# A change to a kernel

A Trainium2 kernel in raw Bass. Each change is traced through the code before it is run; then its result is given, and at the end why.

## The inputs

From the reference program:

~~~python
D_MODEL = 1024
BATCH = 1
SEQ = 1024
DEPTH = 1
HEAD_DIM = 64
A_HEADS = 8
B_HEADS = 8
IDX_HEADS = 8
IDX_DIM = 64
DILATED_PATTERNS = ((128, 1), (512, 4), (2048, 16))
TOPK_MAX = 256
D_A = A_HEADS * HEAD_DIM
D_B = B_HEADS * HEAD_DIM
D_FF = ((8 * D_MODEL + 767) // 768) * 256
ROPE_THETA = 10000.0
RMS_EPS = 1e-6
BLOCK = 128
ATTN_SCALE = HEAD_DIM ** -0.5
IDX_SCALE = (IDX_DIM ** -0.5) * (IDX_HEADS ** -0.5)
IN_SPLITS = (D_A, D_A, D_A, D_B, HEAD_DIM, HEAD_DIM, IDX_HEADS * IDX_DIM, IDX_DIM, IDX_HEADS, D_MODEL, D_MODEL)
IN_OFFSETS = tuple(int(o) for o in np.cumsum(IN_SPLITS)[:-1])
D_IN = int(sum(IN_SPLITS))
MLA_HEADS = 4
MLA_NOPE = 128
MLA_ROPE = 64
MLA_V = 128
Q_LORA = D_MODEL // 4
KV_LORA = D_MODEL // 8
MLA_QK = MLA_NOPE + MLA_ROPE
MLA_WIDTH = MLA_HEADS * MLA_V
DIFF_HEADS = 4
DIFF_D = 64
DIFF_V = 2 * DIFF_D
DIFF_QK_WIDTH = DIFF_HEADS * 2 * DIFF_D
DIFF_WIDTH = DIFF_HEADS * DIFF_V
MIX_WIDTH = MLA_WIDTH + DIFF_WIDTH
D_FF_2 = 4 * D_MODEL
def setup_inputs(seed=0):
    out = dict(first_inputs(seed))
    for name, value in second_inputs(seed + 1).items():
        if name != "x":
            out[name + "_2"] = value
    return out
def setup_inputs(seed=0):
    import zlib
    import numpy as np
    out = dict(_drawn_inputs(seed))
    spreads = {}
    factors = {'norm_mix': 4.861,
     'norm_ffn': 2.951,
     'attn_norm_w_2': 2.816,
     'q_a_norm_w_2': 8.0,
     'kv_a_norm_w_2': 8.0,
     'mla_q_norm_w_2': 8.0,
     'mla_k_norm_w_2': 8.0,
     'diff_q_norm_w_2': 5.674,
     'diff_k_norm_w_2': 6.226,
     'diff_out_norm_w_2': 41.178,
     'mlp_norm_w_2': 9.195}
    for name, (base, spread) in spreads.items():
        noise = np.random.default_rng([zlib.crc32(name.encode()), seed]).standard_normal(out[name].shape)
        drawn = base * np.exp(spread * noise) if base else spread * noise
        out[name] = __import__('jax').numpy.asarray(drawn.astype(out[name].dtype))
    for name, factor in factors.items():
        out[name] = (out[name] * factor).astype(out[name].dtype)
    return out
~~~

## The kernel

This version passes the check below. Parts that the changes do not touch are left out, as marked.

~~~python
from contextlib import ExitStack
import math
import numpy as np
import concourse.bass as bass
from concourse import mybir
F32 = mybir.dt.float32
F32R = mybir.dt.float32r
I32 = mybir.dt.int32
ACT = mybir.ActivationFunctionType
ALU = mybir.AluOpType
AX = mybir.AxisListType
P = 128
T = 1024
D = 1024
QT = T // P
DC = D // P
HALF = 512
# ... lines 18 to 36 left out
def shape_constants():
# ... lines 38 to 53 left out
    blocks = np.kron(np.eye(2), np.ones((64, 64))).astype(f)
# ... lines 55 to 58 left out
        self.sem, self.known, self.count = sem, known, 0
    def mark(self, *key, by=1):
        self.count += by
        self.known[key] = self.count
        return self.sem, by
    def at(self, *key):
        return self.sem, self.known.get(key, 1) if self.known is not None else 1
# ... lines 66 to 75 left out
def _emit(nc, ctx, known, a):
    base0 = (nc.sbuf_base + 63) // 64 * 64
    def at(name, offset, shape, dt=F32):
        return nc.alloc_sbuf_tensor_at(name, shape, dt, offset=base0 + offset)
# ... lines 80 to 87 left out
    ident = at("ident_sb", M0 + 4096, [P, P])
    ones = at("ones_sb", M0 + 4608, [P, P])
    blocks = at("blocks_sb", M0 + 5120, [P, P])
# ... lines 91 to 101 left out
    flip, spare = at("flip", M0 + 7232, [P, QT], I32), at("spare", M0 + 7264, [P, QT])
# ... lines 103 to 189 left out
    crow = [at(f"c{r}", G1 + (56 + 4 * r) * K, [P, T]) for r in range(2)]
# ... lines 191 to 200 left out
    FINISH = {"mlp1": (0, 3, 1, 2), "mlp2": (2, 1, 0, 3)}
# ... lines 202 to 217 left out
    op_t24 = {m: at(f"op_t24_{m}", o + 4 * K, [P, T]) for m, o in ops_at.items()}
    end_even, end_t24, end_t3 = at("end_even", M0, [P, T]), at("end_t24", R0 + 8 * K, [P, T]), at("end_t3", R0 + 6 * K, [P, HALF])
    big = [ctx.enter_context(nc.psum_tensor(f"big{s}", [P, T], F32)) for s in range(2)]
    tbank = [ctx.enter_context(nc.psum_tensor(f"tbank{s}", [P, HALF], F32)) for s in range(2)]
# ... lines 222 to 229 left out
        return next(g for g, (p0, p1) in enumerate(PARTS) if p0 <= pos < p1)
# ... lines 231 to 236 left out
    op_spill = dram("op_spill", [2 * DC, P, 7 * HALF])
# ... lines 238 to 242 left out
    s_rel = sig("big_released")
    s_arel = sig("big_read_act")
    s_tb, s_te = sig("tbank_done"), sig("tbank_read")
# ... lines 246 to 284 left out
    s_ar, s_dr = sig("product_read_act"), sig("product_read_dve")
    s_fn, s_si = sig("act_formed"), sig("silu_done")
# ... lines 287 to 290 left out
    s_dsum, s_dhi, s_dlo = sig("down_weight_sum"), sig("down_weight_hi"), sig("down_weight_lo")
# ... lines 292 to 329 left out
    OUT_OF = {"mlp1": "out", "mlp2": "out2"}
# ... lines 331 to 347 left out
    S = []
# ... lines 349 to 363 left out
        stage = "lin" if name == "va0" else "rope"
# ... lines 365 to 404 left out
    def weave(points):
        if woven and points:
            woven[0][2] -= min(points, woven[0][2])
            if woven[0][2] == 0:
                stage, name, _, after = woven.pop(0)
# ... lines 410 to 426 left out
    def attend(units, filler, late, before=None):
# ... lines 428 to 452 left out
        for n, (s, ti) in enumerate(units):
# ... lines 454 to 478 left out
        for part in range(2):
# ... lines 480 to 506 left out
    for tiles, after in zip(batches[1:], ranks[1:]):
# ... lines 508 to 550 left out
    early = {8 * h + 6: [("dnorm", "dk", h + 1)] for h in range(3)}
    filler[24] = [("krope", "kr", ("tables", "b2"))]
    early[24] = [("cnorm", "cq0")]
# ... lines 554 to 570 left out
    early, late = {}, {}
    late[2] = [("dsq", "do", 2)]
    early[4] = [("donorm", 2)]
    late[4] = [("dsq", "do", 3)]
    early[6] = [("donorm", 3)]
# ... lines 576 to 601 left out
        if stage in ("rope", "lin"):
            return x[0]
        if stage in ("kiwi", "kbvb", "uqr"):
# ... lines 605 to 609 left out
        if stage in ("up", "mh", "out"):
# ... lines 611 to 619 left out
    def n_jobs(stage):
        return D_FF // P if stage == "mlp1" else D_FF2 // P // 2
    def n_sets(stage):
        return (D_FF if stage == "mlp1" else D_FF2) // (2 * P)
    def job_rows(stage, job):
        n = 2 * FINISH[stage].index(job)
        return n, n + 1
    def windows(stage):
# ... lines 628 to 637 stand in the diff
        first = i == 0 or windows(stage)[i - 1][3] < t
        return t + 1 if first and t + 1 < n_sets(stage) else None
    def last_reader(stage, s):
        return max(i for i, (_, s0, s1, _) in enumerate(windows(stage)) if s0 <= s < s1)
# ... lines 642 to 645 left out
    LAST_ACT = 5
    def d_slot_free(stage, i, pos):
        NJ = n_jobs(stage)
        if i == 0:
            done = s_st.base(stage) + 7 * (NJ - 1)
            return [s_al.at(stage, NJ - 1, S3)] if pos == 4 else [(s_st.sem, done + max(pos, 4))]
# ... lines 652 to 673 left out
    def slot_free(stage, q, n):
        if n:
            return s_st.sem, s_st.base(stage) + 7 * (n - 1) + q + 1
        w = last_outs(stage)
        return s_big.at("w", w[0]) if q < 2 else (s_big.at("w", w[1]) if q < 4 else s_big.at("ss", "ffn" if stage == "mlp1" else "mlp2"))
    def step_of(s):
        kind, c, g, _ = s
# ... lines 681 to 715 left out
    def score_key(s, ti, part=-1):
        return ("sc", *s, ti, part % len(parts_of_row(s, ti)))
    def final_score(s):
        return score_key(s, 0 if s[0] in "ab" else 1)
    def tgroups(st):
        last = st["tiles"][1] if st["causal"] else QT - 1
# ... lines 722 to 762 left out
        if key in ("ffn", "mlp2"):
# ... lines 764 to 775 left out
    def x_banks(j):
        if j % 3 == 2:
            return [big[pair[("xin", j)]][:, HALF * h:HALF * h + HALF] for h in range(2)]
        return [b[:, :] for b in (tbank, obank)[j % 3]]
    begun = {tuple(x) for stage, *x in S if stage == "begin"}
    def weights_at(stage, x):
        if stage == "begin":
# ... lines 783 to 788 stand in the diff
    def _(pe):
        tn, on, pn = [0], [0], [0]
        holder, used, turn = [None, None], [0, 0], [0]
        job = {}
# ... lines 793 to 795 left out
        def take(key, by):
            b = 1 - job["bank"] if job and job["bank"] is not None else (0 if used[0] <= used[1] else 1)
            if holder[b] is not None:
                last, reader = holder[b]
                pe.wait_ge(*reader.at(*last))
            holder[b] = (key, by)
# ... lines 802 to 813 stand in the diff
            ins = passes(big[pair[job["key"]]], job["m"], w % 2, job["terms"], job["done"], min(job["done"] + n, total))
            job["done"] = min(job["done"] + n, total)
            if job["done"] == total:
                ins.then_inc(*s_big.mark(*job["key"]))
                s_big.known[("w", w)] = s_big.count
                finished(job["bank"])
                job["bank"] = None
# ... lines 821 to 831 left out
        def weight_job(name, key, m, terms, by=s_rel, end=True):
            if job and job["name"] == name:
                weave(len(job["terms"]))
# ... lines 835 to 840 stand in the diff
            finished(pair[key])
            if end:
# ... lines 843 to 845 left out
        def full_product(key, by, terms, ready=None):
            out = take(key, by)
# ... lines 848 to 858 left out
        def to_tokens(name, src, r0, m, ready, per_bank):
            pe.wait_ge(*ready)
            for b in range(QT // per_bank):
                if tn[0] >= 2:
                    pe.wait_ge(s_te.sem, tn[0] - 1)
# ... lines 864 to 877 left out
        for stage, *x in S:
# ... lines 879 to 935 left out
            elif stage == "v_t":
                name, = x
                src = vf if name[0] == "v" else (dvf if name[0] == "d" else mvf[int(name[2])])
# ... lines 939 to 944 stand in the diff
                pe.wait_ge(*s_stk[c % 2].at(c))
                pe.wait_ge(*s_il.at("k"))
# ... lines 947 to 952 stand in the diff
                            ne = min(n0 + HALF, n1)
                            for q, k in enumerate((kih, kil)):
                                ins = pe.matmul(out[:, n0:ne], qst[c % 2][hh][:, P * i:P * i + P], k[:, n0:ne], start=q == 0, stop=q == 1)
# ... lines 956 to 960 left out
                weight_job(name, (name,), P, chunk_terms(g1h, g1l), by=s_arel)
            elif stage == "sc":
# ... lines 963 to 968 stand in the diff
                    "d": lambda: (s_hn.at("dq", c), s_hn.at("dk", c)),
                    "m": lambda: (s_mlo.at(c), s_mlq.at("q", c), s_mlk.at("kr", c)),
# ... lines 971 to 977 stand in the diff
                            o = HALF * at_ + n0 - k0
                            terms = st["maps"](lane)[m]
# ... lines 980 to 984 left out
            elif stage in ("pt", "pv"):
                s, part = x if stage == "pv" else (x[0], None)
                st = step_of(s)
                kind, c = s[0], s[1]
                once(("v", kind, c), s_te.at("t", {"a": f"va{c}", "b": "vb", "d": f"dv{c}", "m": f"mv{c}"}[kind],
                                             0 if kind == "b" else 1))
                groups = tgroups(st)
                n = nstep[s]
# ... lines 993 to 998 stand in the diff
                        pe.wait_ge(s_te.sem, tn[0] - 1)
                    for n_, kt in enumerate(groups[t]):
                        for ti in range(2):
                            o = P * (2 * n_ + ti)
                            ins = pe.transpose(tbank[tn[0] % 2][:, o:o + P], st["prob"][0][n % 2][:, ti, P * kt:P * kt + P],
                                               ident[:, :])
                    ins.then_inc(*s_tb.mark(s, t))
                    tn[0] += 1
                def product(t):
                    if t == 0 and on[0] >= 2:
                        pe.wait_ge(s_oe.sem, on[0] - 1)
                    pe.wait_ge(*s_te.at(s, t))
# ... lines 1011 to 1044 left out
                else:
# ... lines 1046 to 1049 left out
                        weave()
                    s_ptu.known[("end", s)] = s_ptu.count
# ... lines 1052 to 1057 stand in the diff
                                           HALF * half), end=part == "b")
            elif stage == "out":
# ... lines 1060 to 1066 left out
            elif stage in BLOCKED:
                one = stage == "mlp1"
                out_stage, key, NJ = OUT_OF[stage], "ffn" if one else "mlp2", n_jobs(stage)
                ah, al, _ = a_ops[last_outs(stage)[1] % 2]
                st0 = s_st.loop(stage, total=7 * NJ)
                al0, ar0, dr0 = s_al.base(stage), s_ar.base(stage), s_dr.base(stage)
                p0 = 0 if used[0] <= used[1] else 1
                banks = [tbank[0][:, :], tbank[1][:, :], obank[0][:, :], obank[1][:, :], big[p0][:, 0:HALF], big[p0][:, HALF:T], big[1 - p0][:, 0:HALF]]
                def block_product(q, at_job):
                    pe.wait_ge(s_al.sem, at_job(7, al0 + q + 1))
# ... lines 1077 to 1080 left out
                    ins.then_inc(s_st.sem, 1)
                def out_transposed(j):
                    pe.wait_ge(*s_rel.at(stage, j))
                    if j >= 2:
                        pe.wait_ge(*s_rel.at("yout", j - 2))
                    for i in range(QT):
                        ins = pe.transpose((tbank, obank)[j % 2][i // 4][:, P * (i % 4):P * (i % 4) + P], xres[:, j, P * i:P * i + P], ident[:, :])
                    ins.then_inc(*s_big.mark("yout", j))
# ... lines 1089 to 1094 stand in the diff
                    if q == 6:
                        last, reader = holder[1 - p0]
                        pe.wait_ge(*reader.at(*last))
                    block_product(q, lambda m, c: c)
# ... lines 1099 to 1104 stand in the diff
                            pe.wait_ge(s_ar.sem, i * 2 + (ar0 + q - 1))
                        else:
                            pe.wait_ge(s_dr.sem, i * 7 + (dr0 - 7 + READ_AT[q]))
                        block_product(q, lambda m, c: i * m + c)
                pair[(stage, "p0")] = 1 - p0
                plan = windows(stage)
                def down_product(i, pos):
# ... lines 1112 to 1117 stand in the diff
                        pe.wait_ge(*s_drd.at(stage, i, ADDED_BEFORE[pos]))
                    elif bank_before(stage, i) is not None:
                        pe.wait_ge(*s_drd.at(stage, bank_before(stage, i), BANK_FREE[pos]))
                    elif bank_set(stage, i):
                        pe.wait_ge(*s_dr.at(stage, NJ - 1, "c21"))
                    elif pos < 2:
                        pe.wait_ge(*s_ar.at(stage, NJ - 1, pos))
                    else:
                        pe.wait_ge(*s_dr.at(stage, NJ - 1, "p3" if pos == 2 else "c11"))
# ... lines 1127 to 1138 left out
                if one:
                    for b in range(2):
                        holder[b] = ((stage, "banks"), s_drd)
                        finished(b)
                else:
                    for j in job_rows(stage, plan[-1][0]):
# ... lines 1145 to 1150 stand in the diff
            elif stage == "donorm":
                h, = x
# ... lines 1153 to 1170 left out
    def _(act):
        tn, pn, rn = [0], [0], [0]
# ... lines 1173 to 1180 left out
        def norm(key, j, xj, ready, gain, dest, free=(), scale=1.0):
# ... lines 1182 to 1191 left out
        def weight_hi(stage, q, n):
            ah, _, az = a_ops[last_outs(stage)[1] % 2]
# ... lines 1194 to 1200 left out
            act.activation(ah[q][:, :], az[q][:, :] if src is None else src, ACT.Copy).then_inc(*s_ah.mark(stage, q, n))
        def read_bank(key, dest, width, free=()):
# ... lines 1203 to 1210 left out
        def root(key, mean, dest, free=(), final=None):
            final = dest if final is None else final
# ... lines 1213 to 1247 left out
        for stage, *x in S:
# ... lines 1249 to 1334 left out
            elif stage in ("pt", "pv"):
                s, part = x if stage == "pv" else (x[0], None)
# ... lines 1337 to 1370 left out
            elif stage in blocked_outs:
# ... lines 1372 to 1383 left out
                if j < 4:
                    act.wait_ge(*s_rel.at(stage, j))
# ... lines 1386 to 1391 left out
                else:
# ... lines 1393 to 1399 left out
                    act.wait_ge(*s_rel.at(stage, j))
# ... lines 1401 to 1411 left out
            elif stage in BLOCKED:
                one = stage == "mlp1"
                out_stage, NJ = OUT_OF[stage], n_jobs(stage)
# ... lines 1415 to 1418 left out
                plan = windows(stage)
                def read(m, q, dest, scale=1.0):
                    act.wait_ge(s_st.sem, st0 + 7 * m + q + 1)
                    act.activation(dest, tbank[q][:, :], ACT.Copy, scale=scale).then_inc(*s_ar.mark(stage, m, q))
                def square_act(m, r):
                    act.wait_ge(*s_fn.at(stage, m, r))
                    act.activation(crow[r][:, :], crow[r][:, :], ACT.Square).then_inc(*s_si.mark(stage, m, r))
                def down_hi(i, pos):
                    _, d0, d1, _ = plan[i]
# ... lines 1428 to 1435 left out
                    act.activation(d_hi[slot][:, 0:n, :], d_sum[slot][:, 0:n, :] if src is None else src,
# ... lines 1437 to 1440 left out
                    act.activation(set_h[b][g][:, :, :], set_z[b][g][:, :, :], ACT.Copy).then_inc(*s_seth.mark(stage, at_set, g))
                def exit_row(j):
# ... lines 1443 to 1448 stand in the diff
                        weight_hi(stage, A11, m + 1)
                        if not one:
                            square_act(m - 1, 1)
                        weight_hi(stage, S1, m + 1)
                    elif m and not one:
                        square_act(m - 1, 1)
                    if m:
                        act.wait_ge(*s_fn.at(stage, m - 1, 1))
# ... lines 1457 to 1459 left out
                    else:
                        act.wait_ge(*s_r.at("ss", "ffn" if one else "mlp2"))
# ... lines 1462 to 1476 left out
                    else:
                        set_hi(0, 0)
                        down_hi(0, 0)
                        down_hi(0, 1)
                        set_hi(0, 1)
# ... lines 1482 to 1493 stand in the diff
                            down_hi(0, pos)
                for i in range(len(plan)):
                    loading, leaving = set_loader(stage, i), ends_job(stage, i - 1) and one
# ... lines 1497 to 1502 stand in the diff
                            set_hi(loading, pos - 1)
                        if leaving and pos in (2, 6):
                            exit_row(job_rows(stage, plan[i - 1][0])[pos // 6])
                        if i == len(plan) - 1 and one and pos == 1:
                            act.wait_ge(*s_dlo.at(stage, i, 6))
                            split(last_outs(stage)[1] + 1)
                if one:
                    for j in job_rows(stage, plan[-1][0]):
                        exit_row(j)
            elif stage == "dsq" and x[0] != "do":
                which, h = x
                z = (dqb if which == "dq" else dkb)[h % 2]
                sq, _ = head_norm(which, h)
                act.wait_ge(*s_rel.at(f"{which}{h}"))
                if which == "dk" and h:
                    act.wait_ge(*s_big.at("dnorm", "dq", h))
# ... lines 1519 to 1521 left out
            elif stage == "dsq":
                _, h = x
# ... lines 1524 to 1526 left out
                elif h < 2:
                    act.wait_ge(*s_big.at("dnorm", "dk", h + 1))
                act.activation(out_norm(h)[0][:, :], yd[:, h, :], ACT.Square).then_inc(*s_msq.mark("do", h))
            elif stage == "dnorm":
                which, h = x
                _, rt = head_norm(which, h)
# ... lines 1533 to 1539 left out
            elif stage == "mn0":
                which, h = x
                n = mnorms.index((which, h))
                act.wait_ge(*s_rel.at("mh", h, which))
# ... lines 1544 to 1585 left out
    def _(dve):
# ... lines 1587 to 1590 left out
        on = [0]
# ... lines 1592 to 1658 left out
        for stage, *x in S:
# ... lines 1660 to 1843 left out
                        dve.tensor_scalar(spare[:, i:i + 1], above[:, i:i + 1], -1.0, float(TOPK), ALU.mult, ALU.add).then_inc(*s_tk.mark("spare", i))
# ... lines 1845 to 1893 left out
            elif stage == "nm":
# ... lines 1895 to 1903 left out
                for ti, i, _ in lanes(st, unit)[0:1]:
                    nk = keys(st, i)
                    c = 4 * (n % 2) + 2 * ti
                    p0 = st["prob"][0][n % 2][:, ti, 0:nk]
# ... lines 1908 to 1958 left out
            elif stage in BLOCKED:
                one = stage == "mlp1"
                out_stage, NJ = OUT_OF[stage], n_jobs(stage)
                p0 = pair[(stage, "p0")]
                st0 = s_st.base(stage)
                s_dr.loop(stage, total=0)
                plan = windows(stage)
                even, t24 = op_even[stage][:, :], op_t24[stage][:, :]
# ... lines 1967 to 1972 left out
                c11, c12, c21, c22 = (crow[r][:, HALF * h:HALF * h + HALF] for r in range(2) for h in range(2))
                def add(m, what, dest, one_, other, *waits, op=ALU.add):
                    for w in waits:
                        dve.wait_ge(*w)
                    if isinstance(other, int):
                        dve.wait_ge(s_st.sem, st0 + 7 * m + other + 1)
                    dve.tensor_tensor(dest, one_, banks[other] if isinstance(other, int) else other, op).then_inc(*s_dr.mark(stage, m, what))
                def differ(dest, a_, b_, *key):
                    dve.tensor_tensor(dest, a_, b_, ALU.subtract).then_inc(*s_tf.mark(stage, *key))
                def form(m, r, dest=None):
                    c = crow[r][:, :]
                    if not one:
                        ins = dve.scalar_tensor_tensor(out=c, in0=c, scalar=0.0, in1=r_rep[:, :], op0=ALU.max, op1=ALU.mult)
                    elif r == 0:
                        ins = dve.tensor_tensor(c, c, r_rep[:, :], ALU.mult)
                    else:
                        dve.tensor_tensor(c, c, r_rep[:, :], ALU.mult).then_inc(*s_fn.mark(stage, m, "scaled"))
                        dve.wait_ge(*s_fn.at(stage, m, "scaled"))
                        dve.wait_ge(*s_si.at(stage, m))
                        ins = dve.tensor_tensor(c if dest is None else dest, c, crow[0][:, :], ALU.mult)
                    ins.then_inc(*s_fn.mark(stage, m, r))
                def even_difference(m, row):
                    dve.wait_ge(*(s_fn.at(stage, m, 1) if one else s_si.at(stage, m, 0)))
                    differ(row[:, HALF:T], row[:, HALF:T], row[:, 0:HALF], m, "even")
                def odd_differences(m, even_row, t24_, t3):
                    dve.wait_ge(*(s_fn.at(stage, m, 1) if one else s_si.at(stage, m, 1)))
                    dve.wait_ge(*s_tf.at(stage, m - 1 if one else m, "even"))
                    last_t24 = m - 2 if one else m - 1
                    if last_t24 >= 0:
                        dve.wait_ge(*s_asp["t24"].at(stage, last_t24))
# ... lines 2003 to 2014 left out
                for m in range(NJ):
                    final = m == NJ - 1
                    at_ = lambda what: s_dr.at(stage, m, what)
# ... lines 2018 to 2022 left out
                    if m == 0:
# ... lines 2024 to 2026 left out
                        for j in job_rows(stage, 2):
                            dve.wait_ge(*s_sq.at("ffn" if one else "mlp2", j))
# ... lines 2029 to 2041 stand in the diff
                    if final:
                        break
                    dve.wait_ge(*at_("c21"))
# ... lines 2045 to 2055 left out
                for i, (job, s0, s1, t) in enumerate(plan):
# ... lines 2057 to 2060 left out
                    loading, leaving = set_loader(stage, i), ends_job(stage, i - 1)
# ... lines 2062 to 2066 left out
                    for pos in range(7):
# ... lines 2068 to 2073 left out
                            dve.tensor_tensor(dest[pos], dest[pos], banks_[BANK_OF[pos]], ALU.add).then_inc(
                                *s_drd.mark(stage, i, pos, *(["first"] if pos in ALSO else [])))
# ... lines 2076 to 2081 stand in the diff
                            if one:
                                dve.wait_ge(*s_even.at(stage))
                            odd_differences(NJ - 1, end_even if one else crow[0], end_t24, crow[0][:, 0:HALF] if one else end_t3[:, :])
                            s_tf.known[(stage, "end")] = s_tf.count
                        if loading is not None and pos in (3, 4, 5):
# ... lines 2087 to 2089 left out
                        if ends_job(stage, i) and pos == 5:
                            dve.wait_ge(*s_drd.at(stage, i, 5))
                            dve.tensor_tensor(dest[4], dest[4], u, ALU.add).then_inc(*s_rel.mark(stage, ra))
                            dve.tensor_tensor(z, z, u, ALU.add).then_inc(*s_du.mark(stage, job))
                        if ends_job(stage, i) and pos == 6:
                            dve.wait_ge(*s_drd.at(stage, i, 6))
                            dve.tensor_tensor(dest[6], dest[6], u, ALU.add).then_inc(*s_rel.mark(stage, rb))
# ... lines 2097 to 2100 left out
                for j in job_rows(stage, plan[-1][0]):
                    if one:
                        dve.wait_ge(*s_rel.at(stage, j))
# ... lines 2104 to 2160 left out
    def _(pool):
# ... lines 2162 to 2200 left out
        def add_squares(key, j):
            if key in ("ffn", "mlp2") and j == DC - 1:
                return
            n = nb_of(key)
            pool.wait_ge(*s_sq.at(key, j))
            sq = sq_of(key, j)[:, :]
            if j == 0:
                ins = pool.tensor_copy(ss_of(key)[:, :], sq)
            else:
                pool.wait_ge(*s_ss.at(key, j - 1))
                ins = pool.tensor_tensor(ss_of(key)[:, :], ss_of(key)[:, :], sq, ALU.add)
            ins.then_inc(*s_ss.mark(key, j))
# ... lines 2213 to 2230 left out
        def turn(key, *waits):
            z, part, dest = turn_of(key)
# ... lines 2233 to 2241 left out
        for stage, *x in S:
# ... lines 2243 to 2265 left out
            elif stage == "mn3" and x[0] == "q":
# ... lines 2267 to 2269 left out
                pool.wait_ge(s_wlo.sem, s_wlo.count)
# ... lines 2271 to 2285 left out
            elif stage in BLOCKED:
                NJ, one = n_jobs(stage), stage == "mlp1"
                plan = windows(stage)
# ... lines 2289 to 2294 left out
                def down_lo(i, pos, *waits):
# ... lines 2296 to 2300 left out
                    pool.tensor_tensor(d_lo[slot][:, 0:n, :], d_sum[slot][:, 0:n, :] if src is None else src,
                                       d_hi[slot][:, 0:n, :].bitcast(F32), ALU.subtract).then_inc(*s_dlo.mark(stage, i, pos))
# ... lines 2303 to 2325 left out
                for i in range(len(plan)):
                    leaving = job_rows(stage, plan[i - 1][0]) if one and ends_job(stage, i - 1) else (None, None)
                    if i + 1 < len(plan):
                        down_weights(i + 1, leaving[0])
                    elif one:
                        pool.wait_ge(*s_dp.at(stage, i, 1))
                        split(last_outs(stage)[1] + 1)
                        add_squares("final", leaving[0])
                    if leaving[1] is not None:
                        add_squares("final", leaving[1])
                if one:
                    for j in job_rows(stage, plan[-1][0]):
                        add_squares("final", j)
    @block.sync
    def _(sp):
        def load(w):
            if w >= NW:
                return
            if w >= 2:
                sp.wait_ge(s_wlo.sem, w - 1)
# ... lines 2346 to 2351 left out
        def swap_turn(key):
            z, part, _ = turn_of(key)
            n = TURNS.index(key)
            sp.wait_ge(*s_rel.at(*key))
            if n >= 2:
                sp.wait_ge(*s_rot.at(*TURNS[n - 2]))
            for b in range(0, P, 32):
                o = b + 32 if b % HD == 0 else b - 32
                sp.dma_start(part[b:b + 32, :], z[o:o + 32, :]).then_inc(*s_turn[n % 2].mark(*key, by=16))
# ... lines 2361 to 2371 left out
        sp.dma_start(ident[:, :], a["ident"]).then_inc(*s_cst[1].mark(by=16))
# ... lines 2373 to 2401 left out
        for stage, *x in S:
# ... lines 2403 to 2449 left out
            elif stage == "ysplit":
                sp.wait_ge(s_tk.sem, s_tk.count)
# ... lines 2452 to 2459 left out
            elif stage == "up":
                j, = x
                if j + 1 < DC:
                    for n in range(2):
                        sp.wait_ge(*s_rel.at("up", j, "ab"[n]))
                        sp.dma_start(sgab[n][:, :], g_spill[DC * n + j + 1]).then_inc(*s_gl[n].mark(j + 1, by=16))
                sp.dma_start(xres[:, j, :], x_spill[j]).then_inc(*s_xres.mark("out", by=16))
            elif stage in BLOCKED:
                one = stage == "mlp1"
                NJ, plan = n_jobs(stage), windows(stage)
                st0 = s_st.base(stage)
                def up_weights(n):
# ... lines 2472 to 2475 left out
                    else:
                        sp.wait_ge(s_wlo.sem, last_outs(stage)[1] + 1)
                    for t in range(2):
                        w, f = ((a["w_gate"][0], a["w_up"][0])[t], n) if one else (a["w_up_2"][0], 2 * n + t)
# ... lines 2480 to 2487 stand in the diff
                    elif n % 2 == 0:
                        sp.wait_ge(*s_tf.at(stage, n, "even"))
                        sp.dma_start(out[:, 0:2 * HALF], op_even[stage][:, :]).then_inc(*s_asp["even"].mark(stage, n, by=16))
# ... lines 2491 to 2496 stand in the diff
                    sp.dma_start(out[:, 5 * HALF:7 * HALF], t24[:, :]).then_inc(*s_asp["t24"].mark(stage, n, by=16))
                def load_set(at_set):
                    b = at_set % 4
                    if at_set < 4:
                        sp.wait_ge(s_st.sem, st0 + 7 * (NJ - 1) + (2, 6, 7, 7)[at_set])
                    else:
                        sp.wait_ge(*s_dp.at(stage, last_reader(stage, at_set - 4), 6))
                    for n in (2 * at_set, 2 * at_set + 1) if one else (at_set,):
                        for part in spilled_parts(stage, n):
                            sp.wait_ge(*part)
                    for g, (p0, p1) in enumerate(PARTS):
                        sp.dma_start(set_z[b][g][:, :, :].rearrange("p n c -> p (n c)"),
                                     op_spill[at_set][:, p0 * HALF:p1 * HALF]).then_inc(*s_set[b][g].mark(stage, at_set, by=16))
                def load_down(i):
                    job, d0, d1, _ = plan[i]
                    if i < 2:
                        sp.wait_ge(*s_al.at(stage, NJ - 2, S3))
                        if i:
                            sp.wait_ge(s_st.sem, st0 + 7 * (NJ - 1) + 3)
                    else:
                        sp.wait_ge(*s_dlo.at(stage, i - 2, 6))
# ... lines 2518 to 2526 left out
                sp.wait_ge(*s_rel.at(OUT_OF[stage], DC - 1))
                sp.dma_start(moved, xres[:, ra:ra + 2, :]).then_inc(*s_rows[0].mark(stage, by=16))
                for n in range(2, NJ):
# ... lines 2530 to 2537 stand in the diff
                        sp.wait_ge(*part)
                sp.dma_start(xres[:, ra:ra + 2, :], moved).then_inc(*s_rows[1].mark(stage, by=16))
                load_set(1)
                load_set(2)
                for i in range(len(plan)):
                    if set_loader(stage, i) is not None and set_loader(stage, i) > 2:
                        load_set(set_loader(stage, i))
                    if i + 2 < len(plan):
                        load_down(i + 2)
                    if i == LAST_ACT:
                        if one:
                            sp.wait_ge(*s_fn.at(stage, NJ - 1, 1))
                            sp.dma_start(end_even[:, :], op_spill[(NJ - 1) // 2][:, 0:2 * HALF]).then_inc(*s_even.mark(stage, by=16))
                        spill(NJ - 1)
                if one:
                    for n in range(2):
                        sp.wait_ge(*s_dlo.at(stage, len(plan) - 2 + n, 6))
                        load(last_outs(stage)[1] + 1 + n)
            elif stage == "x1":
                j, = x
                sp.wait_ge(*s_hn.at("x1", j))
# ... lines 2559 to 2563 left out
            elif stage == "oc" and x[0][0] == "d" and x[0][2] == 3 and x[0][1] < 2:
                h = x[0][1]
                sp.wait_ge(*s_rel.at(*final_score(d_steps[h][-1])))
# ... lines 2567 to 2581 left out
            elif stage == "yout":
                j, = x
                sp.wait_ge(*s_rel.at("yout", j))
# ... lines 2585 to 2598 left out
    for _ in range(2):
# ... lines 2600 to 2605 left out
~~~

## The check

Each version is built for the chip and then run in the instruction-level simulator with its race detector on. The run must end, and the outputs must be finite and agree with the reference within bounds. A version can fail by a data race, a semaphore race, a deadlock, NaN or inf, wrong values, a read of memory that it has not written, or a refusal by the build. The simulator fills memory that was never written with NaN and refuses most reads of bytes that still belong to an earlier tile. The race detector takes semaphore waits and drains, with what follows from them, as order. Queue order serves between TensorE's matmuls and transposes, except in the row-tile case below; on another engine it does not order a compute instruction's write after an earlier compute instruction's read, whatever the distance. It also counts as data races, when nothing orders them, two engines on one PSUM bank and 32-partition quadrant, reads included; two matmuls from different row tiles of one tiling mode into one bank and quadrant; and two Pool instructions in which different Q7 cores both read or both write the same 16 partitions, the cores being counted from each operand's start partition. A wait on an engine's compute instruction covers its earlier compute instructions. Most reads of SBUF or PSUM bytes last written under another tensor's name are refused, padding included.

## Change 1, to the kernel above

~~~diff
--- before.py
+++ after.py
@@ -628,10 +628,9 @@
         since, out = [0] * JOBS, []
         for t in range(n_sets(stage)):
             last = t == n_sets(stage) - 1
-            for job in FINISH[stage] if last else [job for job in (0, 3, 1, 2) if job % 3 == t % 3]:
-                end = t if (stage, job, t) == ("mlp1", 3, 9) else t + 1
-                out.append((job, since[job], end, t))
-                since[job] = end
+            for job in FINISH[stage] if last else {0: (0,), 1: (3, 1), 2: (2,)}[t % 3]:
+                out.append((job, since[job], t + 1, t))
+                since[job] = t + 1
         return out
     def set_loader(stage, i):
         t = windows(stage)[i][3]
@@ -783,6 +782,10 @@
             return chunk_of(x[0], x[1:])
         return None if (stage, *x) in begun else chunk_of(stage, x)
     early_pt = {tuple(x) for x in S if x[0] == "pt"}
+    SPARE = {("idx", 0): 8, ("idx", 1): 13, ("idx", 2): 13, ("v_t", "va0"): 16, ("sc", "a", 3, 5, 0, 1): 12, ("nm", "a", 3, 7, 0): 22,
+             ("w", "ga0"): 12, ("nm", "b", 2, 0, 0): 18, ("nm", "b", 1, 3, 0): 14, ("up",): 10, ("blocks", 4): 19, ("blocks", 0): 11,
+             ("down", "mlp1", 3): 15, ("down", "mlp2", 0): 15, ("down", "mlp2", 3): 15, ("dnorm", "dq", 0): 11, ("w", "dq1"): 18, ("sc", "m", 0, 0, 0, 0): 20,
+             ("w", "out2_2"): 14}
     pair = {}
     block = ctx.enter_context(nc.Block())
     @block.tensor
@@ -802,12 +805,22 @@
             finished(b)
             pair[key] = b
             return big[b]
+        def spare(*key, out=None):
+            if key not in SPARE:
+                return
+            if out is None:
+                if tn[0] >= 2:
+                    pe.wait_ge(s_te.sem, tn[0] - 1)
+                out = tbank[tn[0] % 2][:, 0:P]
+            for _ in range(SPARE[key]):
+                pe.transpose(out[:, 0:P], ident[:, :], ident[:, :])
         def weave(points=1, pairs=0):
             n = pairs or 3 * points
             if not job or job["done"] == 3 * len(job["terms"]):
                 return
             w, total = W[job["name"]], 3 * len(job["terms"])
             if job["done"] == 0:
+                spare("w", job["name"])
                 pe.wait_ge(s_wlo.sem, w + 1)
                 take(job["key"], job["by"])
                 job["bank"] = pair[job["key"]]
@@ -835,6 +848,7 @@
                 job.clear()
                 return
             w = W[name]
+            spare("w", name)
             pe.wait_ge(s_wlo.sem, w + 1)
             out = take(key, by)
             passes(out, m, w % 2, terms).then_inc(*s_big.mark(*key))
@@ -939,6 +953,7 @@
                 ready = s_rel.at("mh", int(name[2]), "v") if name[0] == "m" else s_rel.at(name)
                 if name == "dv0":
                     ready = s_hn.at("dv0")
+                spare("v_t", name)
                 to_tokens(name, src, 0, P, ready, 4)
             elif stage == "idx":
                 c, = x
@@ -947,6 +962,8 @@
                 for hh in range(2):
                     for i in range(2, QT):
                         key = ("idx", c, hh, i)
+                        if (hh, i) == (0, 3):
+                            spare("idx", c)
                         out = take(key, s_arel)
                         n1 = P * (i + 1)
                         for n0 in range(0, n1, HALF):
@@ -963,6 +980,10 @@
                 s, ti = x
                 st = step_of(s)
                 kind, c = s[0], s[1]
+                early = (s, ti) == (("m", 0, 0, 0), 0)
+                if early:
+                    out = take(score_key(s, ti, 0), s_rel)
+                    spare("sc", "m", 0, 0, 0, 0, out=out)
                 once(("q", kind, c), *{
                     "a": lambda: (s_rot.at(f"qa{c}"), s_rot.at(f"ka{c}")),
                     "b": lambda: (s_rot.at(f"qb{c}"), s_dup.at("kbvb")),
@@ -971,7 +992,9 @@
                 }[kind]())
                 for part, (k0, k1) in enumerate(parts_of_row(s, ti)):
                     key = score_key(s, ti, part)
-                    out = take(key, s_rel)
+                    if not early:
+                        spare("sc", *s[:3], ti, part)
+                        out = take(key, s_rel)
                     for n0 in range(k0, k1, HALF):
                         ne = min(n0 + HALF, k1)
                         for at_, (lane, i, m) in enumerate(lanes(st, ti)):
@@ -993,6 +1016,7 @@
                 last_kt = groups[-1][-1]
                 def transposed(t):
                     if t == 0:
+                        spare("nm", *s)
                         for ti in range(2):
                             pe.wait_ge(*s_nrm.at(s, ti))
                     if tn[0] >= 2:
@@ -1052,6 +1076,8 @@
                     on[0] += 1
             elif stage == "up":
                 j, = x
+                if j == 0:
+                    spare("up")
                 for half, part in enumerate("ab"):
                     weight_job(f"up{j}", ("up", j, part), P,
                                chunk_terms(g2h, g2l, 4, 4 * half, (lambda k: s_yl.at(4 * half + k)) if j == 0 else None,
@@ -1089,6 +1115,10 @@
                 pe.wait_ge(s_te.sem, tn[0])
                 pe.wait_ge(s_oe.sem, on[0])
                 for q in range(7):
+                    if q == 4:
+                        last, reader = holder[1 - p0]
+                        pe.wait_ge(*reader.at(*last))
+                        spare("blocks", q, out=big[1 - p0][:, HALF:T])
                     pe.wait_ge(*s_blo.at(out_stage, q))
                     if q == 4:
                         pe.wait_ge(*s_arel.at("ss", key))
@@ -1099,6 +1129,7 @@
                     if q == 0:
                         sum_of_squares(key)
                         assert pair[("ss", key)] == p0
+                spare("blocks", 0, out=big[1 - p0][:, HALF:T])
                 with pe.Fori(1, NJ, 1) as i:
                     for q in range(7):
                         if q < 2:
@@ -1112,6 +1143,8 @@
                     _, s0, s1, _ = plan[i]
                     slot, g = d_slot(stage, i, pos), part_of(pos)
                     out, n, at_set = bank_tiles[bank_set(stage, i)][BANK_OF[pos]], pos - PARTS[g][0], s1 - 1
+                    if i == 0:
+                        spare("down", stage, pos, out=big[1 - p0][:, HALF:T])
                     pe.wait_ge(*s_dlo.at(stage, i, pos))
                     pe.wait_ge(*s_setl.at(stage, at_set, g))
                     if pos in ADDED_BEFORE:
@@ -1145,6 +1178,7 @@
                         out_transposed(j)
             elif stage == "dnorm":
                 which, h = x
+                spare("dnorm", which, h)
                 pe.wait_ge(*s_msq.at(which, h))
                 sq, _ = head_norm(which, h)
                 full_product(("dnorm", which, h), s_arel, [(blocks[:, :], sq[:, :])])
@@ -1443,6 +1477,12 @@
                     g = GAINS["final"][0] + j
                     norm("attn2", j, xres[:, j, :], s_rel.at("mlp1", j), "both", g2h[:, j, :], scale=gains[:, g:g + 1])
                     norm("final", j, xres[:, j, :], s_rel.at("mlp1", j), "final", None)
+                def first_row(m):
+                    if one:
+                        act.wait_ge(*s_fn.at(stage, m, 0))
+                        act.activation(crow[0][:, :], crow[0][:, :], ACT.Silu).then_inc(*s_si.mark(stage, m))
+                    else:
+                        square_act(m, 0)
                 for m in range(NJ):
                     ahead = m + 1 < NJ
                     if m and ahead:
@@ -1482,12 +1522,8 @@
                         down_hi(0, 2)
                         down_hi(0, 3)
                         set_hi(0, 2)
-                    if one:
-                        act.wait_ge(*s_fn.at(stage, m, 0))
-                        act.activation(crow[0][:, :], crow[0][:, :], ACT.Silu).then_inc(*s_si.mark(stage, m))
-                    else:
-                        square_act(m, 0)
                     if ahead:
+                        first_row(m)
                         weight_hi(stage, S3, m + 1)
                     else:
                         for pos in (4, 5, 6):
@@ -1497,6 +1533,8 @@
                     for pos in range(7):
                         if i + 1 < len(plan):
                             down_hi(i + 1, pos)
+                        if i == LAST_ACT - 2 and pos == 1:
+                            first_row(NJ - 1)
                         if i == LAST_ACT and not one and pos == 1:
                             square_act(NJ - 1, 1)
                         if loading is not None and pos in (1, 2, 3):
@@ -2029,13 +2067,14 @@
                     add(m, "u2", c21, c21, 4, at_("c11"))
                     add(m, "p3", c12, c21, 3, at_("u2"), op=ALU.subtract)
                     add(m, "c12", c12, c12, c22, at_("p3"), s_ar.at(stage, m, 1))
-                    dve.wait_ge(*at_("c12"))
-                    form(m, 0)
                     if final:
                         for g in range(3):
                             set_lo(0, g)
-                    if not one:
-                        even_difference(m, crow[0])
+                    else:
+                        dve.wait_ge(*at_("c12"))
+                        form(m, 0)
+                        if not one:
+                            even_difference(m, crow[0])
                     add(m, "u3", c21, c21, 6, at_("p3"))
                     add(m, "c22", c22, c22, c21, at_("u3"))
                     add(m, "c21", c21, c21, 5, at_("c22"))
@@ -2076,6 +2115,11 @@
                         if pos in ALSO:
                             both = dest[ALSO[pos]]
                             dve.tensor_tensor(both, both, banks_[BANK_OF[pos]], ALU.add).then_inc(*s_drd.mark(stage, i, pos))
+                        if i == LAST_ACT - 2 and pos == 0:
+                            dve.wait_ge(*s_dr.at(stage, NJ - 1, "c12"))
+                            form(NJ - 1, 0)
+                        if i == LAST_ACT - 1 and pos == 0 and not one:
+                            even_difference(NJ - 1, crow[0])
                         if i == LAST_ACT and pos == 0:
                             form(NJ - 1, 1)
                         if i == LAST_ACT and pos == 4:
@@ -2480,8 +2524,6 @@
                         sp.dma_start(u_raw[n % 2][t][:, :].rearrange("p (k m) -> p k m", k=DC), cols(w, P * f)).then_inc(*s_ur[n % 2][t].mark(stage, n, by=16))
                 def spill(n):
                     out = op_spill[n // 2 if one else n]
-                    last = n == NJ - 1
-                    t24 = end_t24 if last else op_t24[stage]
                     if not one:
                         sp.wait_ge(*s_tf.at(stage, n, "even"))
                         sp.dma_start(out[:, 0:2 * HALF], crow[0][:, :]).then_inc(*s_asp["c0"].mark(stage, n, by=16))
@@ -2491,6 +2533,12 @@
                         return
                     sp.wait_ge(*(s_fn.at(stage, n, 1) if one else s_si.at(stage, n, 1)))
                     sp.dma_start(out[:, 3 * HALF:5 * HALF], crow[1][:, :]).then_inc(*s_asp["c1"].mark(stage, n, by=16))
+                    if one or n != NJ - 2:
+                        spill_sums(n)
+                def spill_sums(n):
+                    out = op_spill[n // 2 if one else n]
+                    last = n == NJ - 1
+                    t24 = end_t24 if last else op_t24[stage]
                     sp.wait_ge(*s_tf.at(stage, n, "odd"))
                     t3 = crow[0] if one else (end_t3 if last else op_even[stage])
                     sp.dma_start(out[:, 2 * HALF:3 * HALF], t3[:, 0:HALF]).then_inc(*s_asp["c0" if one else "t3"].mark(stage, n, by=16))
@@ -2530,8 +2578,13 @@
                     up_weights(n)
                     spill(n - 2)
                 load_down(0)
-                load_set(0)
-                spill(NJ - 2)
+                if one:
+                    load_set(0)
+                    spill(NJ - 2)
+                else:
+                    spill(NJ - 2)
+                    load_set(0)
+                    spill_sums(NJ - 2)
                 load_down(1)
                 for n in (NJ - 3, NJ - 2):
                     for part in spilled_parts(stage, n):
~~~

### Trace

**1. Hunks in order.**
- `windows`: job 3 moves from t%3==0 to t%3==1, and the ("mlp1",3,9) exception goes.
- `SPARE` and `def spare`: dummy PE transposes of `ident` into `tbank[tn%2]` or a given bank.
- - Calls in `weave`, `weight_job`, `v_t`, `idx`, `sc`, `transposed`, `up`, `dnorm`.
- `sc`: `take` for ("m",0,0,0), ti 0 is hoisted.
- Blocked PE: the wait on `holder[1-p0]` moves from q==6 to q==4. Spares go to `big[1-p0][:, HALF:T]`, also in `down_product` for i==0.
- ACT: `first_row(NJ-1)` moves to window 3, pos 1.
- DVE: `form(NJ-1,0)` moves to window 3, pos 0. The mlp2 even difference moves to window 4, pos 0.
- SP: `spill_sums` is split out; for mlp2 `spill(NJ-2)` precedes `load_set(0)`.

**2. Plan by hand.** D_FF = 2816, so mlp1 has 11 sets and NJ = 22; mlp2 has 16 sets and NJ = 16. mlp1 windows: 0:(0,0..1), 1:(3,0..2), 2:(1,0..2), 3:(2,0..3), 4:(0,1..4), 5:(3,2..5), 6:(1,2..5), 7:(2,3..6), ending in (0,10..11),(3,8..11),(1,8..11),(2,9..11). Every job covers 0..11 once. Width is at most 3, as before. mlp1 goes from 18 windows to 17; mlp2 stays at 24.

**3. Are the four set buffers reused too soon?** Loaders: i=0 gives set 1, i=1 set 2, i=3 set 3, i=4 set 4, i=5 set 5. Set 4 waits `s_dp.at(stage, last_reader(stage, 0), 6)`, window 3. Set 5 waits window 4, set 6 (i=7) window 6, set 7 (i=8) window 7, set 8 (i=9) window 8, set 10 (i=12) window 11. Each last reader precedes the loading window, so neither a cycle nor an early overwrite of a set buffer arises.

**4. Is set 1 ready for window 1, which now needs it?** ACT runs `set_hi(1, ...)` at window 0, pos 1 to 3, and DVE the low part at pos 3 to 5. PE at window 1 waits `s_setl.at(stage, 1, g)`. SP issued `load_set(1)` before its window loop. DVE in window 0 needs only PE's window 0. Window 5 needs set 4, prepared in window 4 after dp(3,6); that also resolves.

**5. Window 1 is now two sets wide; the last windows change parity.** `load_down(1)` writes two sets' weights instead of one, behind the same wait `st0 + 7*(NJ-1) + 3`. The raw layout and `d_slot_free` for i≥1 are left out. The mlp1 tail waits on `s_dlo.at(stage, len(plan) - 2 + n, 6)` before `load(last_outs(stage)[1] + 1 + n)`. With 17 windows the slot parity behind those numbers may flip. The layout of those slots is not printed, so this stays a risk and not a finding.

**6. DVE tail of the final job.** The removed lines include `dve.wait_ge(*at_("c12"))`. Does "c22" now write c22 while "c12" may still read it? "c12" reads c22; "u3" follows it on DVE, and "c22" waits `at_("u3")`, which covers the earlier "c12". "u3" rewrites c21 after p3 has been waited on. Ordered.

**7. Moved first row.** At window 3, DVE waits `s_dr.at(stage, NJ - 1, "c12")`, then forms crow[0]. ACT at pos 1 waits `s_fn.at(stage, m, 0)` and applies Silu or Square. DVE at i==5, pos 0 needs `s_si.at(stage, m)` for mlp1: it is there. For mlp2, `even_difference` at i==4 waits `s_si.at(stage, m, 0)`, incremented in window 3. Cycle? DVE's (3,0) needs PE (3,0), whose hi weights ACT made in window 2. ACT before `first_row` needs only window-4 weights with pos 0 and 1. No cycle. Mark order on `s_fn`, `s_si` and `s_tf` follows each queue's program order.

**8. SP spill.** The removed `last` and `t24` are used only in lines now inside `spill_sums`, which defines both. For mlp1, n=20 returns at `n % 2 == 0`; n=21 calls `spill_sums`. For mlp2, `spill(14)` waits even(14) and `s_si.at(stage, 14, 1)`. ACT squares row 1 of job 14 at the top of job 15, before `set_hi(0,0)`, so putting `load_set(0)` after it cannot block. `spill_sums(14)` follows `load_set(0)`, and odd(14) comes before DVE's set_lo. `spill(15)` at i==5 waits even(15), produced in window 4: satisfied.

**9. Default spare bank.** `pe.wait_ge(s_te.sem, tn[0] - 1)`: the last use of `tbank[tn%2]` was number tn-1, and the wait covers its read. The following real transpose waits for the same value. For tn<2, the bank's earlier readers were those of the x tiles; a weight product before `v_t` already needed every normalized chunk. After mlp1, `dnorm dq 0` follows the dq0 product, which consumed chunks released after DVE's last `s_drd` adds. That closes it, apart from unprinted readers of `x_banks`.

**10. Legality and names.** `pe.transpose` from fp32 SBUF `ident` into 128 fp32 PSUM columns is the form already used. The local `def spare` shadows the tensor `spare` only inside the PE function; DVE keeps the tensor. `early` is likewise local there. `ident` is written by the DMA at the start.

**11. Hoisted take.** For ("m",0,0,0), ti 0, `take(score_key(s, ti, 0), s_rel)` runs once. A second part would share the bank without a take. One part is expected; `parts_of_row` is not printed. The spare columns are then overwritten by score matmuls issued later on PE, where the Trainium skill's PSUM page has matmul writes land in issue order.

**12. Eighth bank.** The block products use `tbank`, `obank`, `big[p0]` and `big[1-p0][:, 0:HALF]`, never `big[1-p0][:, HALF:T]`. The holder wait at q==4 precedes the first spare there; `sum_of_squares` takes p0, per its assert, so `holder[1-p0]` is the right one. In `down_product` at i==0, does a reader own that bank? The waits `s_ar.at(stage, NJ - 1, pos)`, "p3" and "c11" for bank set 0 belong to `tbank` and `obank`; set 1 waits "c21", the big banks. Window 0 is presumably set 0, so the spare touches an idle bank. Per the skill's PSUM page a collision needs the same bank and quadrant.

**13. Weighing.** Every printed chain closes. The riskiest visible access is the spare into the eighth bank, closed by `pe.wait_ge(*reader.at(*last))` at q==4. The remaining doubt is step 5: widths and parity of down-weight slots, which would show as a race. The forecast is a pass.

Verdict before the run: it passes the check (chance of passing: 64 in 100).

### Result

The version failed with a data race.

~~~text
RaceCondition: Single-core race (core 0)
WRITE(w_raw0_53) without proper synchronization with prior op READ(d_raw0_357) which is Activation instruction #1032, but this WRITE is only synchronized with Activation instructions through #1028. The current op is SDMA packets on HWDGE queue of SP (qSPDynamicHW) engines 0,1,2,3,4,5,6,7,8,9,10,11,12,13,14,15 (#397 on engine 0).
Prior Instruction I-15441 : ACT Activation wait:S[down_product_done]>=106 out=[dt.float32r@d_hi_0_359_set:[[384, 128], [1, 256]]] in=[dt.float32@d_raw0_357_set:[[1536, 128], [256, 2], [1, 128]], 0, 1, 0] func=ActivationFunctionType.Copy  update:S[down_weight_hi]++1
Current Instruction I-26811 :  SP DMACopy wait:S[w_lo_done]>=53 out=[dt.float32@w_raw0_53_set:[[1024, 128], [128, 8], [1, 128]]] in=[dt.float32@in_w_in_2_set+1472:[[1984, 128], [253952, 8], [1, 128]]] queue=qSPDynamicHW mode=Copy oob_is_err=True cce_op=AluOpType.bypass single_packet=False ant_dge_precooked=True  update:S[w_loaded0]+=16
~~~

## Trying a fix

Step 5 named this parity risk. With 17 windows, `load` of weight 54 (`w_raw0_53`, wait 53) waits only for window 15, while window 16 likely reads `d_raw0_357` (106 = 7 * 15 + 1). Both loads must wait for window 16; one wait also covers `w_raw1` if it spans both raw buffers.

~~~diff
--- before.py
+++ after.py
@@ -2605,5 +2605,5 @@
                 if one:
                     for n in range(2):
-                        sp.wait_ge(*s_dlo.at(stage, len(plan) - 2 + n, 6))
+                        sp.wait_ge(*s_dlo.at(stage, len(plan) - 1, 6))
                         load(last_outs(stage)[1] + 1 + n)
             elif stage == "x1":
~~~

The low part of window 16, position 6, follows every read of the raw weights, so both buffers are free at either load. ACT already waits for that same low part before its `split`, so no cycle forms: Pool makes it before its own split. The remaining risk is in left-out lines, where slots of the split weights or banks may also assume 18 windows, and in later spare transposes that the first fault hid. Chance of passing: 72 in 100.

The patched version passed the check.

The run confirms that waiting for window 16 before the first load cures the fault; the patched version was not run on a chip. The second load had that wait already, so nothing was added to it, and the change keeps everything it set out to do. "Both loads must wait for window 16" is not shown for the second; what `w_raw1` spans is a guess at left-out lines.

## Why change 1 failed

The deciding rule comes from the code and the message: a buffer may be overwritten only after its own last readers. Before the change, 18 windows made `len(plan) - 2 + n` name windows 16 and 17, which matched the buffers of the first and second load; the weight numbers did not move when the count became odd. With 17 windows the first load waits only for window 15, while window 16 still reads the buffer that this load overwrites. A chip can be harmed: nothing orders the DMA behind ACT's read. The Trainium skill's DMA page says that the DMA engines wait on no semaphore themselves, so only what the issuing sequencer waited for holds the DMA back.

The trace in hindsight. Step 5 reached the place and left it: "With 17 windows the slot parity behind those numbers may flip. The layout of those slots is not printed, so this stays a risk and not a finding." The exact layout was not needed. The printed `load_down` waits on `i - 2`, which points to two alternating buffers. The tail pairs `len(plan) - 2 + n` with `load(last_outs(stage)[1] + 1 + n)`, and nothing in the change moves the weight number. Step 2's own count, 18 to 17, flips one side of that pairing only. The patched version alters just that wait, and it passed.

Step 13's "Every printed chain closes" is false, since the printed tail wait names a window too early for the first load, and the step ranks the eighth-bank spare above this access. Step 1 misreads a hunk when it says that the wait on `holder[1-p0]` moves from q==6 to q==4: the diff adds a wait at `q == 4` and leaves the one under `if q == 6:` in place, which does no harm.

To carry over. When a change alters the number of trips over alternating buffers, recompute by parity every tail wait that names trips from the end, and match each to the buffer the following load overwrites. An odd change in the count swaps them.
